# A change to a kernel

A Trainium2 kernel in Tile. Each change is traced through the code before it is run; then its result is given, and at the end why.

## The inputs

From the reference program:

~~~python
D_MODEL = 1024
BATCH = 1
SEQ = 1024
DEPTH = 1
CHUNK = 64
EPS = 1e-6
SSD_EXPAND = 2
SSD_INNER = SSD_EXPAND * D_MODEL
SSD_HEAD_DIM = 64
SSD_HEADS = SSD_INNER // SSD_HEAD_DIM
SSD_GROUPS = 4
SSD_HPG = SSD_HEADS // SSD_GROUPS
SSD_STATE = 128
SSD_CONV = 4
SSD_XBC = SSD_INNER + 2 * SSD_GROUPS * SSD_STATE
SCONV_DIM = D_MODEL
SCONV_K = 3
FFN_HIDDEN = ((8 * D_MODEL + 767) // 768) * 256
IN_SIZES = (SSD_INNER, SSD_XBC, SSD_HEADS, SCONV_DIM, SCONV_DIM, SCONV_DIM, D_MODEL, D_MODEL)
IN_DIM = sum(IN_SIZES)
IN_SPLITS = tuple(int(v) for v in np.cumsum(IN_SIZES)[:-1])
kernel_name = 'hybrid_ssd_shortconv_gated_block'
_drawn_inputs = setup_inputs
def setup_inputs(seed: int = 0) -> dict:
    key = jax.random.key(seed)
    ks = jax.random.split(key, 20)
    f32 = jnp.float32
    def nrm(k, shape, scale):
        return jax.random.normal(k, shape, f32) * scale
    x = jax.random.normal(ks[0], (BATCH, SEQ, D_MODEL), f32)
    dt_init = jnp.exp(jax.random.uniform(ks[5], (DEPTH, SSD_HEADS), f32, np.log(1e-3), np.log(1e-1)))
    dt_bias = dt_init + jnp.log(-jnp.expm1(-dt_init))
    return {
        'x': x,
        'norm_mix_w': 1.0 + nrm(ks[1], (DEPTH, D_MODEL), 0.05),
        'w_in': nrm(ks[2], (DEPTH, D_MODEL, IN_DIM), D_MODEL ** -0.5),
        'ssd_conv_w': nrm(ks[3], (DEPTH, SSD_CONV, SSD_XBC), SSD_CONV ** -0.5),
        'ssd_conv_b': nrm(ks[4], (DEPTH, SSD_XBC), 0.01),
        'dt_bias': dt_bias,
        'a_log': jnp.log(jax.random.uniform(ks[6], (DEPTH, SSD_HEADS), f32, 1.0, 16.0)),
        'd_skip': 1.0 + nrm(ks[7], (DEPTH, SSD_HEADS), 0.1),
        'ssd_norm_w': 1.0 + nrm(ks[8], (DEPTH, SSD_INNER), 0.05),
        'w_ssd_proj': nrm(ks[9], (DEPTH, SSD_INNER, D_MODEL), SSD_INNER ** -0.5),
        'sconv_w': nrm(ks[10], (DEPTH, SCONV_K, SCONV_DIM), SCONV_K ** -0.5),
        'w_sconv_proj': nrm(ks[11], (DEPTH, SCONV_DIM, D_MODEL), SCONV_DIM ** -0.5),
        'w_o': nrm(ks[12], (DEPTH, D_MODEL, D_MODEL), D_MODEL ** -0.5),
        'norm_ffn_w': 1.0 + nrm(ks[13], (DEPTH, D_MODEL), 0.05),
        'w_gate': nrm(ks[14], (DEPTH, D_MODEL, FFN_HIDDEN), D_MODEL ** -0.5),
        'w_up': nrm(ks[15], (DEPTH, D_MODEL, FFN_HIDDEN), D_MODEL ** -0.5),
        'w_down': nrm(ks[16], (DEPTH, FFN_HIDDEN, D_MODEL), FFN_HIDDEN ** -0.5),
        'final_norm_w': 1.0 + nrm(ks[17], (D_MODEL,), 0.05),
    }
def setup_inputs(seed=0):
    import zlib
    import numpy as np
    out = dict(_drawn_inputs(seed))
    spreads = {}
    factors = {'ssd_conv_b': 8.0}
    for name, (base, spread) in spreads.items():
        noise = np.random.default_rng([zlib.crc32(name.encode()), seed]).standard_normal(out[name].shape)
        drawn = base * np.exp(spread * noise) if base else spread * noise
        out[name] = __import__('jax').numpy.asarray(drawn.astype(out[name].dtype))
    for name, factor in factors.items():
        out[name] = (out[name] * factor).astype(out[name].dtype)
    return out
~~~

## The kernel

This version passes the check below. Parts that the changes do not touch are left out, as marked.

~~~python
from contextlib import ExitStack
import concourse.bass as bass
import concourse.tile as tile
from concourse import mybir
from concourse._compat import with_exitstack
from concourse.masks import make_identity, make_upper_triangular
F32 = mybir.dt.float32
F32R = mybir.dt.float32r
AF = mybir.ActivationFunctionType
ALU = mybir.AluOpType
P = 128
S = 1024
D = 1024
KT = D // P
NT = S // P
G = 4
HPG = 8
H = G * HPG
# ... lines 19 to 22 left out
C0 = B0 + G * NS
DT0 = C0 + G * NS
SB0 = DT0 + H
SC0 = SB0 + D
SX0 = SC0 + D
GA0 = SX0 + D
GB0 = GA0 + D
# ... lines 30 to 34 left out
def hybrid_block(ctx: ExitStack, tc: tile.TileContext, x, nmw, w_in, cw, cb, dtb, alog, dsk, snw,
                 wssd, scw, wsc, wo, nfw, wg, wu, wd, fnw, out):
# ... lines 37 to 41 left out
    cp = ctx.enter_context(tc.tile_pool(name="cp", bufs=1))
    pp = ctx.enter_context(tc.tile_pool(name="pp", bufs=NPAGES))
    sp = ctx.enter_context(tc.tile_pool(name="sp", bufs=2))
    sm = ctx.enter_context(tc.tile_pool(name="sm", bufs=8, space=bass.MemoryType.PSUM))
    dr = ctx.enter_context(tc.tile_pool(name="dr", bufs=1, space=bass.MemoryType.DRAM))
# ... lines 47 to 53 left out
        return sm.tile([P, 512], F32, tag="sm", name=nm(s))
    HB = (P, 2, 512)
    def split(src, s, shape, neg=False):
        hi = page(s + "h", shape, F32R)
        lo = page(s + "l", shape, F32R)
        if neg:
            nc.scalar.activation(hi, src, AF.Copy, scale=-1.0)
            nc.vector.scalar_tensor_tensor(lo, src, -1.0, hi.bitcast(F32), op0=ALU.mult, op1=ALU.subtract)
        else:
            nc.scalar.activation(hi, src, AF.Copy)
            nc.vector.tensor_sub(lo, src, hi.bitcast(F32))
# ... lines 65 to 90 left out
    def rows_sq_on(eng, acc, s):
        src, xn, ssq = acc
        i = len(xn)
        t, r = page(s + "n"), src[i]
# ... lines 95 to 99 left out
    def rows_acc(src, s):
        return src, [], sp.tile([P, len(src)], F32, tag="ssq", name=nm(s + "ss"))
    def rows_sq(src, s, engs="aaaa"):
        acc = rows_acc(src, s)
        for e in engs:
            rows_sq_on(e, acc, s)
        return acc
    def rows_scale(src, xn, ssq, act=(), pool=()):
        r = rstd_of(ssq, D, "n")
        for i in range(len(src)):
            if i in pool:
                nc.gpsimd.tensor_scalar(xn[i], src[i], r[:, i:i + 1], 1.0, op0=ALU.mult, op1=ALU.mult)
            elif i in act:
                nc.scalar.activation(xn[i], src[i], AF.Copy, scale=r[:, i:i + 1])
            else:
                nc.vector.tensor_scalar_mul(xn[i], src[i], r[:, i:i + 1])
        return xn
    def fill(rows, raw, half, wcol):
        for k in range(KT):
# ... lines 119 to 122 left out
            for i in range(4):
                nc.tensor.transpose(pt[:, i * P:(i + 1) * P], rows[i][:, k * P:(k + 1) * P], ident)
# ... lines 125 to 130 left out
    class Slab:
        def __init__(self, src, shape, s="w"):
            self.src, self.shape, self.s = src, shape, s
            self.st = self.hl = None
        def load(self):
            if self.st is None:
                self.st = page(self.s + "s", self.shape)
                nc.sync.dma_start(self.st, self.src)
        def split(self):
            if self.hl is None:
                self.load()
# ... lines 142 to 144 left out
    def wslab(w, c0, cols=P, r0=0):
        return Slab(w[r0:r0 + D, c0:c0 + cols].rearrange("(k p) f -> p k f", p=P), (P, KT, cols))
    def wrows(w, r0, n, c0, cols):
        return Slab(w[r0:r0 + n * P, c0:c0 + cols].rearrange("(k p) f -> p k f", p=P), (P, n, cols))
    side = []
    def pump(n=1):
        for _ in range(n):
            while side:
                try:
                    next(side[0])
# ... lines 155 to 161 left out
    def pump_aux():
        while aux:
            try:
                next(aux[0])
# ... lines 166 to 169 left out
    def run(jobs):
        slabs = [j[0] for j in jobs]
        for i, (slab, pe, ev) in enumerate(jobs):
            slab.split()
            for k in range(i + 1, min(i + 1 + LS, len(slabs))):
                slabs[k].split()
            for k in range(i + 1, min(i + 1 + LD, len(slabs))):
                slabs[k].load()
            wh, wl = slab.hl
            slab.hl = None
            ev(pe(wh, wl))
            del wh, wl
    def every(gen):
        for _ in gen:
            pass
    xt = [page("x") for _ in range(NT)]
    wdt_s = sp.tile([P, KT * H], F32, tag="eb", name="wdts").rearrange("p (k h) -> p k h", h=H)
    warm = cp.tile([P, 1], F32, name="warm")
    nc.scalar.activation(warm, epst, AF.Sqrt)
# ... lines 189 to 201 stand in the diff
    d2 = cp.tile([16, 2], F32, name="d2")
# ... lines 203 to 212 stand in the diff
    nmc = cols[:, 96:104]
    nfc = cols[:, 104:112]
    cbc = lambda i: cols[:, 112 + i:113 + i]
    snc = lambda i: cols[:, 136 + i:137 + i]
    scc = lambda k, i: cols[:, 152 + k * 8 + i:153 + k * 8 + i]
# ... lines 218 to 232 stand in the diff
    pac = cp.tile([P, NT, H], F32, name="pac")
    V = nc.vector
    def time_steps(ps):
        a = cp.tile([P, 1], F32, name="a")
        nc.scalar.activation(a, al, AF.Exp)
        V.tensor_scalar_mul(a, a, -1.0)
        t1, t2 = page("ts", (P, 4, 256)), page("ts", (P, 4, 256))
        u, e, r, q, ac = t1[:, 0], t1[:, 1], t1[:, 2], t1[:, 3], t2[:, 0]
        raw = page("tr", (H, S))
        for hf in range(2):
            nc.scalar.activation(raw[:, hf * 512:hf * 512 + 512], ps[hf][:H], AF.Identity, bias=dtbc)
        for i in range(4):
            nc.sync.dma_start(u[32 * i:32 * i + 32, :], raw[:, i * 256:i * 256 + 256])
        nc.gpsimd.memset(ac, 1.0)
# ... lines 247 to 252 stand in the diff
            V.tensor_scalar_add(r, e, 2.0)
            V.reciprocal(r, r)
            yield
            V.tensor_mul(e, e, r)
            V.tensor_mul(q, e, e)
            V.tensor_scalar_mul(r, q, 2.0 / 17)
            yield
            for n in (15, 13, 11, 9, 7, 5, 3):
                V.scalar_tensor_tensor(r, r, 2.0 / n, q, op0=ALU.add, op1=ALU.mult)
                if n in (11, 5):
                    yield
            V.scalar_tensor_tensor(r, r, 2.0, e, op0=ALU.add, op1=ALU.mult)
            V.scalar_tensor_tensor(u, u, 0.0, r, op0=ALU.max, op1=ALU.add)
            yield
            V.tensor_scalar_mul(e, u, a)
            V.tensor_tensor_scan(q, ac, e, 0.0, op0=ALU.mult, op1=ALU.add)
# ... lines 269 to 279 left out
            nc.scalar.activation(e, q, AF.Exp)
            keep(e_d, e)
            yield
            V.tensor_mul(r, r, u)
            yield
            for src, dst in ((u, dtt), (q, pac), (r, wdt)):
                pt = bank("tt")
                for c in range(2):
                    nc.tensor.transpose(pt[:, c * P:(c + 1) * P], src[:, c * P:(c + 1) * P], ident)
                for c in range(2):
                    nc.scalar.activation(dst.rearrange("p (q c) h -> p c q h", c=2)[:, c],
                                         pt[:, c * P:(c + 1) * P].rearrange("p (q h) -> p q h", h=H), AF.Copy)
            yield
        side.append(rest())
    halves, norms, kept = {}, [], {}
# ... lines 295 to 309 stand in the diff
    def prep(j):
        g, c = items[j]
        ab = bufs[j] = page("ab", (P, HPG, P))
        nc.sync.dma_start(ab.rearrange("p h l -> p (h l)"),
                          ac_d[c, g * HPG:g * HPG + HPG].rearrange("h l -> (h l)").partition_broadcast(P))
    def prep_eb(j):
        g, c = items[j]
        if c > 0:
            eb = bufs["e", j] = sp.tile([P, 4, P], F32, tag="eb", name=nm("eb"))
            for i in range(2):
                nc.sync.dma_start(eb[64 * i:64 * i + 64, :, :],
                                  e_d[c, g * HPG:g * HPG + HPG].rearrange("(r j) l -> j r l", j=2)[i].partition_broadcast(64))
    def prep2(j):
        g, c = items[j]
        ab = bufs[j]
# ... lines 325 to 386 left out
    def part2(j):
# ... lines 388 to 393 left out
        state = cur.get("state")
# ... lines 395 to 414 left out
        for r in range(4):
            for i in range(2):
                nc.tensor.matmul(pdg[64 * i:64 * i + 64, r * P:(r + 1) * P], xx[:, 0, 2 * r + i, :],
                                 ab[:, 2 * r + i, :], start=True, stop=True)
        if c > 0:
            V.tensor_add(t, t, pdg)
        for i in range(2):
            o = slice(i * 2 * P, i * 2 * P + 2 * P)
            src = (t if c > 0 else pdg)[:, o].rearrange("p (r l) -> p r l", l=P)
            V.tensor_add(y[i], y[i], src)
        if c % 4 == 3:
            norms.append(norm(g, c // 4, *cur.pop(j // 4)["y"]))
        if j + 2 < len(items):
            prep_eb(j + 2)
    def norm(g, hf, y0, y1):
# ... lines 430 to 437 stand in the diff
        yield
        for y, z in zip(ys, (zs, z)):
            nc.gpsimd.tensor_mul(y, y, z)
        yield
        yield
        sa, sb = page("sa", HB), page("sa", HB)
        nc.scalar.activation(sa, y0, AF.Square)
        nc.scalar.activation(sb, y1, AF.Square)
        yield
        V.tensor_add(sa, sa, sb)
        V.tensor_add(sa[:, 0], sa[:, 0], sa[:, 1])
        yield
        yield
        pq = bank("pq")
        for c in range(4):
            nc.tensor.matmul(pq[:, c:c + 1], sa[:, 0, c * P:(c + 1) * P], ones, start=True, stop=True)
        rs = rstd_of(pq[:, 0:4], INNER // G, "g")
        yield
        yield
        prt = bank("prt")
        nc.tensor.transpose(prt[:4, :P], rs, ident)
        rst = sp.tile([4, P], F32, tag="rst", name=nm("rst"))
        nc.scalar.activation(rst, prt[:4, :P], AF.Copy)
        rd_ = rs_d[2 * g + hf]
        nc.sync.dma_start(rd_, rst)
        rbc = page("rbc", (P, 512))
        nc.sync.dma_start(rbc, rd_.rearrange("c l -> (c l)").partition_broadcast(P))
        yield
        yield
        yield
# ... lines 468 to 477 stand in the diff
        b11, b21 = kept.pop(g)
        b12, b22 = ys
        t1, t2 = page("s1", HB), page("s2", HB)
        for t, a, b, f in ((t1, b11, b12, "T1"), (t2, t1, b22, "T2"), (b12, b12, b22, "T3"), (b21, b21, t2, "T4")):
            V.tensor_add(t, a, b)
            nc.sync.dma_start(yt_d[f][256 * g:256 * g + 256, :].rearrange("(k p) f -> p k f", p=P), t)
            yield
    def scans():
        def step_norms():
            for n in list(norms):
                if next(n, 0) == 0:
                    norms.remove(n)
        def one(f, j):
            f(j)
            step_norms()
# ... lines 493 to 503 left out
                one(part2, j - 1)
                yield
        one(part2, len(items) - 1)
        yield
        while norms:
            step_norms()
            yield
    def conv_silu(i):
        def f(u):
            acc = page("cv")
            nc.scalar.activation(acc, u, AF.Identity, bias=cbc(i), scale=cwc(3, i))
            yield
            for sh in (1, 2, 3):
                V.scalar_tensor_tensor(acc[:, sh:], u[:, :S - sh], cwc(3 - sh, i), acc[:, sh:],
                                       op0=ALU.mult, op1=ALU.add)
                if sh < 3:
# ... lines 520 to 532 stand in the diff
    def conv_sc(j):
        def f(u):
            held[j] = u
            return
            yield
        return f
    def conv_sx(j):
        def f(u):
            sc = held[j]
            V.tensor_mul(sc, u, sc)
            yield
            v = held[j] = page("v")
            nc.scalar.activation(v, sc, AF.Copy, scale=scc(2, j))
            yield
            for sh in (1, 2):
                V.scalar_tensor_tensor(v[:, sh:], sc[:, :S - sh], scc(2 - sh, j), v[:, sh:],
                                       op0=ALU.mult, op1=ALU.add)
                yield
        return f
    def conv_sb(j):
        def f(u):
            v = held.pop(j)
            V.tensor_mul(v, u, v)
            nc.sync.dma_start(v_d[j], v)
            yield
            if j in (5, 7):
                aux.append(v_sums(j - 5))
        return f
    def gate_raw(dst):
        hold = []
        def f(ps, hf):
            if hf == 0:
                hold.append(page("gt"))
            nc.scalar.activation(hold[0][:, hf * 512:hf * 512 + 512], ps, AF.Copy)
            if hf:
                nc.scalar.dma_start(dst, hold.pop())
# ... lines 569 to 571 left out
    B_OF = {1: "B11", 2: "B21", 3: "B22", 4: "T4", 5: "T1", 6: "T2", 7: "T3"}
# ... lines 573 to 577 left out
    def weight_sums(kind, d, pieces):
        for w1, r1, w2, r2, at, n in pieces:
            def blk_of(a, b):
                i, l = (a, b) if kind == "S" else (b, a)
                return ((w1, w2)[l - 1])[(r1, r2)[l - 1]:(r1, r2)[l - 1] + n, (i - 1) * 512:i * 512]
            f = [None] + [d[f"{kind}{i}"][at:at + n, :] for i in range(1, 5)]
            if kind == "S":
# ... lines 585 to 599 left out
    def weight_forms(s, kind, kh):
        return {f"{kind}{i}": dr.tile([kh * P, 576], F32, name=f"{s}_d{i}")[:, 0:512] for i in range(1, 5)}
    FU = FT // 2
    sc_d, ss_d = weight_forms("sc", "S", 4), weight_forms("ss", "S", 8)
    wo_d, w_d = weight_forms("wo", "T", 4), weight_forms("wd", "T", FU)
    vt_d, yt_d = weight_forms("vt", "T", 4), weight_forms("yt", "T", 8)
    def yk(l, k):
        return k // 2 * 4 + 2 * l + k % 2
    def v_sums(k):
        return weight_sums("T", vt_d, [(v_g[0], k * P, v_g[1], k * P, k * P, 256)])
    def all_weight_sums():
        yield from weight_sums("S", sc_d, [(wsc, a, wsc, 512 + a, a, 256) for a in (0, 256)])
        yield from weight_sums("S", ss_d, [(wssd, 512 * g, wssd, 512 * g + 256, 256 * g, 256) for g in range(G)])
        yield from weight_sums("T", wo_d, [(wo, a, wo, 512 + a, a, 256) for a in (0, 256)])
        yield from weight_sums("T", w_d, [(wd, a, wd, FU * P + a, a, n)
# ... lines 615 to 620 left out
    def wfrm(d, f, k, n):
        return lambda t: nc.sync.dma_start(t, d[f][k * P:(k + n) * P, :].rearrange("(k p) f -> p k f", p=P))
    class Chunk:
# ... lines 624 to 627 left out
        def load(self):
            self.raw = []
            for f, of, s in ((self.g.fa, A_OF, "ca"), (self.g.fb, B_OF, "cb")):
                src = f(of[self.n], self.k, self.w)
                if callable(src):
                    t = page(s, (P, self.w, 512))
                    src(t)
                    src = t
                self.raw.append(src)
# ... lines 637 to 644 left out
        def pe(self, m):
# ... lines 646 to 648 left out
            if self.k == 0 and n in (2, 5):
                if m == 0:
                    g.chain["d"] = []
                if m % 2 == 0:
                    g.chain["d"] += [bank("gd"), bank("gd")]
            o = self.bank(m)
            mo = slice(m * P, (m + 1) * P)
            (ah, al), (bh, bl) = self.ops
            for k in range(self.w):
                mmc(o, ah[:, k, mo], al[:, k, mo], bh[:, k, :], bl[:, k, :],
# ... lines 659 to 664 left out
    class Stream:
        def __init__(self, *gemms):
            self.chunks = [c for g in gemms for c in g.chunks]
            self.at = self.ld = self.sp = 0
        def ahead(self, loads, splits):
            while self.ld < min(loads, len(self.chunks)):
                self.chunks[self.ld].load()
                self.ld += 1
# ... lines 673 to 675 left out
        def step(self):
            c = self.chunks[self.at]
            self.at += 1
            self.ahead(self.at + 4, self.at + 2)
# ... lines 680 to 687 left out
    T = {}
    def put(name, pages):
        T[name] = []
        for pg in pages:
            T[name].append(split(pg, "t", HB))
            yield
    def half_b(name, k):
        h, l = T[name][k // 2]
        return h[:, k % 2, :], l[:, k % 2, :]
    class Pair:
# ... lines 698 to 701 left out
        def sums(self, what):
# ... lines 703 to 705 left out
            elif what == "S2":
                self.s2 = page("s2", (P, 4, P))
                V.tensor_sub(self.s2, x[:, 4:8], y[:, 0:4])
            elif what == "S1":
                V.tensor_add(x[:, 0:4], x[:, 0:4], x[:, 4:8])
            elif what == "S4":
# ... lines 712 to 715 left out
        def hi(self, what):
            if what in ("A1", "S4"):
                t = [page("wh", (P, KT, P), F32R), page("wl", (P, KT, P), F32R)]
# ... lines 719 to 731 left out
        def pe(self, n):
            ah, al = self.ops.pop(n)
# ... lines 734 to 738 left out
            for k in range(4):
                bh, bl = half_b(B_OF[n], k)
                mmc(o, ah[:, k], al[:, k], bh, bl, k == 0 and n in (1, 2, 5), k == 3 and n in (2, 3, 4))
        def ev(self, n):
# ... lines 743 to 746 left out
            elif n == 2:
                V.tensor_add(self.u1[:, lo], self.u1[:, lo], self.d)
            elif n == 6:
                nc.scalar.activation(self.u1[:, hi], self.b, AF.Copy)
            elif n == 5:
                self.u2 = page("u")
                nc.scalar.activation(self.u2[:, hi], self.d, AF.Copy)
            elif n == 7:
                V.tensor_add(self.u2[:, hi], self.u2[:, hi], self.b)
            elif n == 3:
# ... lines 757 to 764 left out
    x_pairs = [Pair(XBC0 + i * P, (conv_silu(i), conv_silu(i + 1))) for g in range(G)
# ... lines 766 to 781 left out
    slots = [(p, n) for n in (1, 2, 5, 6, 7, 3, 4) for p in first] + \
# ... lines 783 to 797 left out
    def load_pairs(n):
        while loaded[0] < min(n, len(pairs)):
            pairs[loaded[0]].y.load()
            pairs[loaded[0]].x.load()
# ... lines 802 to 807 left out
    def z_raw(i):
        def f(ps, hf):
            if hf == 0:
                z_held.append((i, page("gt")))
            nc.scalar.activation(z_held[-1][1][:, hf * 512:hf * 512 + 512], ps, AF.Copy)
            if hf and len(z_held) == 3:
                for k, t in z_held:
                    nc.scalar.activation(t, t, AF.Silu)
                    nc.scalar.dma_start(z_d[k], t)
                z_held.clear()
        return f
    direct = [(wslab(w_in, i * P), z_raw(i)) for i in range(10, 16)]
    for j in range(KT):
        direct += [(wslab(w_in, GA0 + j * P), gate_raw(ga_d[j])), (wslab(w_in, GB0 + j * P), gate_raw(gb_d[j]))]
    scan_steps = scans()
    turn, SCAN_STEPS = [0, 0], 2 * G * NT + 1
    def pump_scan(n=1):
        for _ in range(n):
            next(scan_steps, None)
    def direct_hi(slab):
        slab.load()
        slab.hl = page("wh", slab.shape, F32R), page("wl", slab.shape, F32R)
        nc.scalar.activation(slab.hl[0], slab.st, AF.Copy)
    def direct_lo(slab):
        V.tensor_sub(slab.hl[1], slab.st, slab.hl[0].bitcast(F32))
        slab.st = None
    def direct_tile(i):
        slab, ev = direct[i]
        wh, wl = slab.hl
        slab.hl = None
        for hf in range(2):
            ps = bank("pr")
            for k in range(KT):
# ... lines 841 to 850 stand in the diff
                    pump_aux()
                if i + 1 < len(direct) and (hf, k) == (0, 1):
                    direct_hi(direct[i + 1][0])
                if i + 1 < len(direct) and (hf, k) == (0, 7):
                    direct_lo(direct[i + 1][0])
                if i + 2 < len(direct) and (hf, k) == (0, 2):
                    direct[i + 2][0].load()
            ev(ps, hf)
    TO = {1: (0, 0), 2: (0, 0), 6: (0, 1), 5: (1, 1), 7: (1, 1), 3: (0, 1), 4: (1, 0)}
    class Merge:
        def __init__(self, gd, plus):
            self.gd, self.plus = gd, plus
            self.c, self.g = {}, {}
        def first(self, c):
            n = c.n
            if n not in (2, 7, 3, 4):
                return
# ... lines 868 to 875 stand in the diff
        def ev(self, n, m, o):
            i, j = TO[n]
            if n in (1, 6, 5) and m == 0:
                self.c[i, j] = [page("mc", HB) for _ in range(2)]
            if n == 4:
                t = self.g[i, j][m // 2]
                V.scalar_tensor_tensor(t[:, m % 2, :], t[:, m % 2, :], -1.0, o, op0=ALU.mult, op1=ALU.mult)
                self.c[i, j] = self.g[i, j]
            else:
                t = self.c[i, j][m // 2][:, m % 2, :]
                if n in (1, 6, 5):
                    nc.scalar.activation(t, o, AF.Copy, scale=1.0 if i == j else -1.0)
                else:
                    (V.tensor_add if i == j else V.tensor_sub)(t, t, o)
            if m == 3 and n in (2, 7, 3, 4):
                side.append(self.gated(n, i, j))
        def gated(self, n, i, j):
# ... lines 893 to 901 left out
            del self.g[i, j]
            if self.plus is not None:
                yield from self.sums(n)
        def sums(self, n):
            c = self.c
            if n == 3:
                c["S1"], c["S2"] = [page("s1", HB) for _ in range(2)], [page("s2", HB) for _ in range(2)]
                for p in range(2):
                    V.tensor_sub(c["S1"][p], c[0, 1][p], c[1, 1][p])
                    yield
                for p in range(2):
                    V.tensor_sub(c["S2"][p], c["S1"][p], c[0, 0][p])
                    yield
                c["S3"] = c[0, 1]
                for p in range(2):
                    V.tensor_sub(c[0, 1][p], c[0, 0][p], c[0, 1][p])
                    yield
            if n == 4:
                c["S4"] = [page("s4", HB) for _ in range(2)]
# ... lines 921 to 946 stand in the diff
    def fb_o(f, k, n):
        return wfrm(wo_d, f, k, n) if f[0] == "T" else blk(wo, 4 * (int(f[1]) - 1) + k, n, int(f[2]) - 1)
    h1 = [None] * NT
    hn = [None] * NT
    sq1 = cp.tile([P, NT, 2], F32, name="sq1")
    def ev_o(n, m, o):
        i, j = TO[n]
        t = 4 * i + m
        no = slice(j * 512, j * 512 + 512)
        (V.tensor_add if j else V.tensor_sub)(h1[t][:, no], h1[t][:, no], o)
        if n in (2, 3, 7, 4):
            if hn[t] is None:
                hn[t] = page("hn")
            nc.scalar.activation(hn[t][:, no], h1[t][:, no], AF.Square, accum_out=sq1[:, t, j:j + 1])
    def first_o(c):
# ... lines 962 to 965 left out
    def h1_rows(half, act):
# ... lines 967 to 969 left out
        rows = rows_scale([h1[t] for t in ts], [hn[t] for t in ts], s, act=act)
# ... lines 971 to 973 left out
        return rows
    gv = Gemm(4, fa_v, fb_v, ORDER, NEG_A, mv.ev, mv.first)
    gy = Gemm(8, fa_y, fb_y, ORDER, NEG_A, my.ev, my.first)
    go = Gemm(4, fa_o, fb_o, (1, 5, 6, 3, 2, 7, 4), NEG_B, ev_o, first_o)
    ms = Stream(gv, gy, go)
    h1_d = [dr.tile([P, D], F32, name=f"h1_d{i}") for i in range(NT)]
    u_d = [dr.tile([P, FU, 512], F32, name=f"u_d{i}") for i in range(7)]
    U_AT = {"A11": 0, "A12": 1, "A22": 2, "S1": 3, "S2": 4, "S3": 5, "S4": 6}
    def ffn_phase():
        T = {}
        nfn = cp.tile([P, KT], F32, name="nfn")
        V.tensor_scalar_mul(nfn, nfc, -1.0)
        def put(name, pages):
            T[name] = []
            for pg in pages:
                T[name].append(split(pg, "t", HB))
                yield
        def wcol(half, k):
            return (nfn if half == k // 4 else nfc)[:, k:k + 1]
        raw0, raw1 = ([], []), ([], [])
        def first_half():
# ... lines 995 to 997 left out
            yield from fill(rows0, raw0, 0, wcol)
            yield from put("B11", raw0[0])
            yield from put("B21", raw0[1])
        def second_half(rows):
            yield from fill(rows, raw1, 1, wcol)
            t1 = [page("t1", HB) for _ in range(2)]
            for k in range(2):
                V.tensor_add(t1[k], raw1[0][k], raw0[0][k])
# ... lines 1006 to 1008 left out
            raw0[0].clear()
            every(put("T2", t2))
            yield
            every(put("T1", t1))
# ... lines 1013 to 1015 left out
            every(put("T3", raw1[0]))
            yield
            every(put("B22", raw1[1]))
            yield
            for k in range(2):
                V.tensor_sub(raw0[1][k], raw0[1][k], t2[k])
            every(put("T4", raw0[1]))
            yield
        later = []
        def unit(u):
# ... lines 1026 to 1032 left out
            def load(f):
                t = raw[f] = page("ws", (P, 4, 2, P))
                first, second = MADE[f]
                for j, w in enumerate((wg, wu)):
                    nc.sync.dma_start(*block(first, t, j, w))
                if second in raw and second[0] == "S":
                    nc.gpsimd.dma_start(t, raw[second], accum_op=ALU.add)
                elif second is not None:
                    for j, w in enumerate((wg, wu)):
                        nc.gpsimd.dma_start(*block(second, t, j, w), accum_op=ALU.add)
            def prep(n):
                opd[n] = split(raw[A_OF[n]], "w", (P, 4, 2, P))
            def pe(n):
# ... lines 1046 to 1050 left out
                for m in range(2):
                    o = cur["b" if n in (1, 6, 7, 4) else "d"][m]
                    for k in range(4):
                        th, tl = T[B_OF[n]][k // 2]
# ... lines 1055 to 1059 left out
            def ev(n):
                b, d = cur.get("b"), cur.get("d")
# ... lines 1062 to 1065 left out
                elif n == 2:
# ... lines 1067 to 1071 left out
                elif n == 6:
# ... lines 1073 to 1075 left out
                elif n == 5:
# ... lines 1077 to 1079 left out
                elif n == 7:
# ... lines 1081 to 1084 left out
                elif n == 3:
# ... lines 1086 to 1110 left out
            return [(lambda n=n: prep(n), lambda n=n: pe(n), lambda n=n: ev(n)) for n in ORDER], load
# ... lines 1112 to 1137 left out
        weights, rows = early_weights(), first_half()
        while ms.at < len(ms.chunks):
            c = ms.step()
            pump(2)
            if c.n in (6, 3) or c.n == 2:
                next(weights, None)
            for _ in range({(7, 0): 2, (7, 2): 4, (4, 0): 6, (4, 2): 2}.get((c.n, c.k), 0)):
                next(rows, None)
        every(weights)
        every(rows)
# ... lines 1148 to 1154 left out
        for _ in range(4):
            next(gen, None)
        steps[1][2]()
        for _ in range(4):
            next(gen, None)
        steps[7][1]()
        steps[7][2]()
        next(gen, None)
        steps[8][1]()
        next(gen, None)
        steps[8][2]()
        for s in range(2, 6):
            steps[s][1]()
            steps[s][2]()
            next(gen, None)
# ... lines 1170 to 1172 left out
        every(gen)
# ... lines 1174 to 1178 left out
        def fb_d(f, k, n):
            return wfrm(w_d, f, k, n) if f[0] == "T" else blk(wd, FU * (int(f[1]) - 1) + k, n, int(f[2]) - 1)
# ... lines 1181 to 1205 left out
        def finish(ms):
            s = sp.tile([P, len(ms), 1], F32, tag="fss", name=nm("fss"))
            V.tensor_add(s, sq[:, ms[0]:ms[-1] + 1, 0:1], sq[:, ms[0]:ms[-1] + 1, 1:2])
            return rstd2_of(s.rearrange("p a b -> p (a b)"), D, "f")
# ... lines 1210 to 1228 left out
        for i, (_, pe, ev) in enumerate(rest):
            load_to(14 + i)
            while later and next(later[0], 0) == 0:
# ... lines 1232 to 1238 left out
        for gen in later:
            every(gen)
        fb.append(page("fb"))
        while ds.at < len(ds.chunks) - 3:
            q = ds.at
# ... lines 1244 to 1258 left out
        tail = ds.chunks[ds.at:]
# ... lines 1260 to 1271 left out
    first[0].y.load()
    more_loads()
    for p in first[1:]:
        p.y.load()
    nc.sync.dma_start(wdt_s, w_in[:, DT0:DT0 + H].rearrange("(k p) f -> p k f", p=P))
    for p in first:
        p.x.load()
# ... lines 1279 to 1281 left out
    def wdt_split():
        for d in range(2):
            t = sp.tile([P, 512], F32R, tag="st", name=nm("wdt"))
            wdt_hl.append(t[:, 0:KT * H].rearrange("p (k h) -> p k h", h=H))
        nc.scalar.activation(wdt_hl[0], wdt_s, AF.Copy)
        V.tensor_sub(wdt_hl[1], wdt_s, wdt_hl[0].bitcast(F32))
    def steps_pe(hf, part):
        wh, wl = wdt_hl
        if part == 0:
            steps_ps.append(bank("ts"))
        names = ((("B11",), ("B21",)), (("B11", "T1"), ("B22",)))[hf][part]
        todo = [(n, k) for n in names for k in range(4)]
        for j, (n, k) in enumerate(todo):
            bh, bl = half_b(n, k)
            kw = 4 * part + k
            mmc(steps_ps[hf][:H], wh[:, kw, :], wl[:, kw, :], bh, bl, j == 0 and part == 0,
                j == len(todo) - 1 and part == 1)
    a0 = rows_sq(xt[0:4], "x", "avav")
    a1 = rows_acc(xt[4:8], "x")
    del xt
    pc = bank("pc")
# ... lines 1303 to 1309 stand in the diff
        pt = turned[k] = bank("pt")
        for i in range(4):
            nc.tensor.transpose(pt[:, i * P:(i + 1) * P], rows[i][:, k * P:(k + 1) * P], ident)
    def turned_out(raw, k):
        if k % 2 == 0:
            raw[k // 4].append(page("br", HB))
        o, pt = raw[k // 4][-1][:, k % 2, :], turned.pop(k)
        if k % 2 == 0:
            nc.scalar.activation(o, pt, AF.Copy, scale=nmc[:, k:k + 1])
        else:
            V.tensor_scalar_mul(o, pt, nmc[:, k:k + 1])
    p0, p1, p2 = first
    for k in range(4):
        turn_rows(r0, k)
    turned_out(raw0, 0)
    turned_out(raw0, 1)
    p0.hi("A1")
    turned_out(raw0, 2)
    turned_out(raw0, 3)
    p0.lo("A1")
    for k in range(4, 8):
        turn_rows(r0, k)
    every(put("B11", raw0[0]))
    p0.pe(1)
    wdt_split()
    steps_pe(0, 0)
    rows_sq_on("v", a1, "x")
    rows_sq_on("a", a1, "x")
    p1.hi("A1")
    p1.lo("A1")
    p1.pe(1)
    rows_sq_on("v", a1, "x")
    rows_sq_on("a", a1, "x")
    p0.ev(1)
    p2.hi("A1")
    p2.lo("A1")
# ... lines 1346 to 1354 stand in the diff
        V.tensor_scalar_mul(v3, v3, -1.0)
    del a0, r0
    def second_half():
        t1, t2 = [[page("t1", HB) for _ in range(2)] for _ in range(2)]
        for k in range(KT):
            if k % 2 == 0:
                raw1[k // 4].append(page("br", HB))
            turn_rows(r1, k)
            pt = turned.pop(k)
            o = k % 4 // 2, k % 2
            nc.scalar.activation(raw1[k // 4][o[0]][:, o[1], :], pt, AF.Copy, scale=nmc[:, k:k + 1])
            less = (raw0[0] if k < 4 else t1)[o[0]][:, o[1], :]
            V.scalar_tensor_tensor((t1, t2)[k // 4][o[0]][:, o[1], :], pt, nmc[:, k:k + 1], less,
                                   op0=ALU.mult, op1=ALU.subtract)
            if k == 3:
                raw0[0].clear()
                for j in range(2):
                    nc.sync.dma_start(b12_d[j], raw1[0][j])
                every(put("T1", t1))
            yield
        every(put("T2", t2))
        yield
        every(put("B22", raw1[1]))
# ... lines 1378 to 1380 left out
        every(put("T3", raw1[0]))
# ... lines 1382 to 1384 left out
        for k in range(2):
            V.tensor_sub(raw0[1][k], raw0[1][k], t2[k])
        every(put("T4", raw0[1]))
        raw0[1].clear()
# ... lines 1389 to 1391 left out
    for i in range(7 * NF):
# ... lines 1393 to 1395 left out
        for _ in range(turns.get(i, 0)):
            next(gen, None)
# ... lines 1398 to 1405 left out
    every(gen)
    def d_skip_columns():
        V.tensor_copy(rd, d2.unsqueeze(2).to_broadcast([16, 2, 64]))
        pd2 = bank("pd2")
        nc.tensor.transpose(pd2[:, 0:16], rd.rearrange("a b c -> a (b c)"), ident[:16, :16])
        V.tensor_copy(cols[:, 176:192], pd2[:, 0:16])
    sums = all_weight_sums()
    n_slots = len(slots)
    for i in range(7 * NF, n_slots):
        slot(i)
        if i == 7 * NF + 4:
            time_steps(steps_ps)
            del steps_ps[:]
        if i == 7 * NF + 14:
            d_skip_columns()
        make(i)
        load_pairs((i + 11) // 7 + 1)
        pump()
        if i % 3 == 0:
            next(sums, None)
# ... lines 1426 to 1463 stand in the diff
_INS = ['x', 'norm_mix_w', 'w_in', 'ssd_conv_w', 'ssd_conv_b', 'dt_bias', 'a_log', 'd_skip', 'ssd_norm_w',
        'w_ssd_proj', 'sconv_w', 'w_sconv_proj', 'w_o', 'norm_ffn_w', 'w_gate', 'w_up', 'w_down', 'final_norm_w']
_OUTS = [((1, 1024, 1024), 'float32')]
def kernel(**inputs):
    import numpy as _np
    import concourse.bacc as _bacc
    import concourse.tile as _tile
    from concourse import mybir as _mybir
    from concourse.bass_utils import run_bass_kernel_spmd as _run
    nc = _bacc.Bacc("TRN2", target_bir_lowering=False, num_devices=1)
    arrays, args = {}, []
    for name in _INS:
        a = _np.ascontiguousarray(inputs[name])
        arrays[f"in_{name}_dram"] = a
        args.append(nc.dram_tensor(f"in_{name}_dram", a.shape, _mybir.dt.from_np(a.dtype), kind="ExternalInput").ap())
# ... lines 1479 to 1485 left out
~~~

## The check

Each version is built for the chip and then run in the instruction-level simulator with its race detector on. The run must end, and the outputs must be finite and agree with the reference within bounds. A version can fail by a data race, a semaphore race, a deadlock, NaN or inf, wrong values, a read of memory that it has not written, or a refusal by the build. The simulator fills memory that was never written with NaN and refuses most reads of bytes that still belong to an earlier tile. Tile gives a tile its slot at its first write; tiles of one tag take their slots in the order in which the code first writes them, while other ready work may be reordered; a deadlock over slots is found when the kernel is built.

## Change 1, to the kernel above

~~~diff
--- before.py
+++ after.py
@@ -189,13 +189,13 @@
     for i in range(4):
         nc.sync.dma_start(xt[i], x[i * P:(i + 1) * P, :])
     ra = cp.tile([96, P], F32, name="ra")
-    nc.scalar.dma_start(ra, cw[0].rearrange("k (i p) -> (k i) p", p=P))
+    nc.gpsimd.dma_start(ra, cw[0].rearrange("k (i p) -> (k i) p", p=P))
     rb = cp.tile([80, P], F32, name="rb")
-    nc.scalar.dma_start(rb[0:8, :], nmw.rearrange("o (i p) -> (o i) p", p=P))
-    nc.scalar.dma_start(rb[8:16, :], nfw.rearrange("o (i p) -> (o i) p", p=P))
-    nc.scalar.dma_start(rb[16:40, :], cb.rearrange("o (i p) -> (o i) p", p=P))
-    nc.scalar.dma_start(rb[40:56, :], snw.rearrange("o (i p) -> (o i) p", p=P))
-    nc.scalar.dma_start(rb[56:80, :], scw[0].rearrange("k (i p) -> (k i) p", p=P))
+    nc.gpsimd.dma_start(rb[0:8, :], nmw.rearrange("o (i p) -> (o i) p", p=P))
+    nc.gpsimd.dma_start(rb[8:16, :], nfw.rearrange("o (i p) -> (o i) p", p=P))
+    nc.gpsimd.dma_start(rb[16:40, :], cb.rearrange("o (i p) -> (o i) p", p=P))
+    nc.gpsimd.dma_start(rb[40:56, :], snw.rearrange("o (i p) -> (o i) p", p=P))
+    nc.gpsimd.dma_start(rb[56:80, :], scw[0].rearrange("k (i p) -> (k i) p", p=P))
     def more_loads():
         for i in range(4, NT):
             nc.sync.dma_start(xt[i], x[i * P:(i + 1) * P, :])
@@ -203,10 +203,10 @@
     dtbc = cp.tile([H, 1], F32, name="dtbc")
     al = cp.tile([P, 1], F32, name="al")
     def small_loads():
-        nc.sync.dma_start(d2, dsk.rearrange("o (i j) -> (o i) j", j=2))
-        nc.sync.dma_start(dtbc, dtb.rearrange("o h -> h o"))
+        nc.gpsimd.dma_start(d2, dsk.rearrange("o (i j) -> (o i) j", j=2))
+        nc.gpsimd.dma_start(dtbc, dtb.rearrange("o h -> h o"))
         for q in range(4):
-            nc.sync.dma_start(al[32 * q:32 * q + 32, :], alog.rearrange("o h -> h o"))
+            nc.gpsimd.dma_start(al[32 * q:32 * q + 32, :], alog.rearrange("o h -> h o"))
     rd = cp.tile([16, 2, 64], F32, name="rd")
     cols = cp.tile([P, 192], F32, name="cols")
     cwc = lambda k, i: cols[:, k * 24 + i:k * 24 + i + 1]
@@ -218,15 +218,18 @@
     dkc = lambda i: cols[:, 176 + i:177 + i]
     ac_d = dr.tile([NT, H, P], F32, name="ac_d")
     e_d = dr.tile([NT, H, P], F32, name="e_d")
-    xbc_d = [dr.tile([P, S], F32, name=f"xbc_d{i}") for i in range(24)]
-    z_d = [dr.tile([P, S], F32, name=f"z_d{i}") for i in range(16)]
+    xbc_g = [dr.tile([6 * P, S], F32, name=f"xbc_g{i}") for i in range(G)]
+    z_g = [dr.tile([512, S], F32, name=f"z_g{i}") for i in range(G)]
+    z_d = [z_g[i // 4][i % 4 * P:i % 4 * P + P, :] for i in range(16)]
     b12_d = dr.tile([2, P, 2, 512], F32, name="b12_d")
     y_g = [dr.tile([512, S], F32, name=f"y_g{i}") for i in range(G)]
     v_g = [dr.tile([512, S], F32, name=f"v_g{i}") for i in range(2)]
-    y_d = [y_g[i // 4][i % 4 * P:i % 4 * P + P, :] for i in range(16)]
+    xbc_d = [xbc_g[i // 4][(2 + i % 4) * P:(3 + i % 4) * P, :] for i in range(16)] + \
+        [xbc_g[i % 4][i // 4 % 2 * P:i // 4 % 2 * P + P, :] for i in range(16, 24)]
     v_d = [v_g[i // 4][i % 4 * P:i % 4 * P + P, :] for i in range(KT)]
-    ga_d = [dr.tile([P, S], F32, name=f"ga_d{i}") for i in range(KT)]
-    gb_d = [dr.tile([P, S], F32, name=f"gb_d{i}") for i in range(KT)]
+    ga_a, gb_a = dr.tile([D, S], F32, name="ga_a"), dr.tile([D, S], F32, name="gb_a")
+    ga_d = [ga_a[i * P:i * P + P, :] for i in range(KT)]
+    gb_d = [gb_a[i * P:i * P + P, :] for i in range(KT)]
     rs_d = [dr.tile([4, P], F32, name=f"rs_d{i}") for i in range(2 * G)]
     dtt = cp.tile([P, NT, H], F32, name="dtt")
     wdt = cp.tile([P, NT, H], F32, name="wdt")
@@ -247,6 +250,8 @@
         nc.gpsimd.memset(ac.rearrange("h (c l) -> h c l", l=P)[:, :, 0:1], 0.0)
         def rest():
             yield
+            yield
+            yield
             V.scalar_tensor_tensor(e, u, -1.0, u, op0=ALU.mult, op1=ALU.max)
             nc.scalar.activation(e, e, AF.Exp, scale=-1.0)
             yield
@@ -295,15 +300,13 @@
     def want(i, part):
         if i < 2 * G:
             g, o = i // 2, i % 2 * 512
-            bcx = [xbc_d[16 + g], xbc_d[20 + g]] + xbc_d[4 * g:4 * g + 4]
             if part < 2:
                 t = page("bc", (P, 4, 256))
-                for j in range(4):
-                    nc.sync.dma_start(t[:, j, :], bcx[j][:, o + part * 256:o + part * 256 + 256])
+                src = xbc_g[g][0:512, o + part * 256:o + part * 256 + 256]
             else:
                 t = page("x1", HB)
-                for j in range(2):
-                    nc.sync.dma_start(t[:, j, :], bcx[4 + j][:, o:o + 512])
+                src = xbc_g[g][512:768, o:o + 512]
+            nc.sync.dma_start(t, src.rearrange("(j p) l -> p j l", p=P))
             halves[i, part] = t
     items = [(g, c) for g in range(G) for c in range(NT)]
     bufs, cur = {}, {}
@@ -430,8 +433,7 @@
         ys, o = (y0, y1), slice(hf * 512, hf * 512 + 512)
         for i in range(2):
             z = page("z", HB)
-            for r in range(2):
-                nc.sync.dma_start(z[:, r, :], z_d[4 * g + 2 * i + r][:, o])
+            nc.sync.dma_start(z, z_g[g][256 * i:256 * i + 256, o].rearrange("(r p) l -> p r l", p=P))
             if i == 0:
                 zs = z
         yield
@@ -468,10 +470,11 @@
         for r in range(4):
             z = ys[r // 2][:, r % 2]
             V.scalar_tensor_tensor(z, z, snc(4 * g + r), rbc, op0=ALU.mult, op1=ALU.mult)
-            if hf == 0 or r > 1:
-                nc.sync.dma_start(y_d[4 * g + r][:, o], z)
             if r % 2:
                 yield
+                if hf == 0 or r > 1:
+                    nc.sync.dma_start(y_g[g][128 * (r - 1):128 * (r + 1), o].rearrange("(r p) l -> p r l", p=P),
+                                      ys[r // 2])
         if hf == 0:
             kept[g] = ys
             return
@@ -520,13 +523,13 @@
                     yield
             del u
             nc.scalar.activation(acc, acc, AF.Silu)
-            nc.sync.dma_start(xbc_d[i], acc)
+            nc.scalar.dma_start(xbc_d[i], acc)
             yield
         return f
     def silu_z(i):
         def f(u):
             nc.scalar.activation(u, u, AF.Silu)
-            nc.sync.dma_start(z_d[i], u)
+            nc.scalar.dma_start(z_d[i], u)
             yield
         return f
     held = {}
@@ -841,10 +844,8 @@
                 bh, bl = half_b(f"B{k // 4 + 1}{hf + 1}", k % 4)
                 mm3(ps, wh[:, k, :], wl[:, k, :], bh, bl, k == 0, k == KT - 1)
                 turn[0] += 1
-                due = turn[0] * SCAN_STEPS // (len(direct) * 2 * KT - 30)
-                if turn[0] > len(direct) * 2 * KT - 30:
-                    pump_scan(turn[0] % 3 == 0)
-                elif due > turn[1]:
+                due = turn[0] * SCAN_STEPS // (len(direct) * 2 * KT - 4)
+                if due > turn[1]:
                     turn[1] = due
                     pump_scan()
                 if k % 8 == 5:
@@ -868,8 +869,8 @@
             i, j = TO[n]
             if c.k == 0:
                 self.g[i, j] = [page("gt", HB) for _ in range(2)]
-                for m in range(4):
-                    nc.sync.dma_start(self.g[i, j][m // 2][:, m % 2, :], self.gd[4 * i + m][:, j * 512:j * 512 + 512])
+                for m in range(2):
+                    cols_of(self.gd[512 * i + 256 * m:512 * i + 256 * m + 256, :], j, 2)(self.g[i, j][m])
             if c.k == 2:
                 for t in self.g[i, j]:
                     nc.scalar.activation(t, t, AF.Sigmoid)
@@ -921,26 +922,24 @@
                 for p in range(2):
                     V.tensor_add(c["S4"][p], c[1, 0][p], c["S2"][p])
                     yield
-    mv = Merge(gb_d, None)
-    my = Merge(ga_d, mv.c)
+    mv = Merge(gb_a, None)
+    my = Merge(ga_a, mv.c)
     def a_raw(w, at):
         return lambda f, k, n: blk(w, at(int(f[2]) - 1, k), n, int(f[1]) - 1)
     def fa_v(f, k, n):
         return wfrm(sc_d, f, k, n) if f[0] == "S" else a_raw(wsc, lambda l, k: 4 * l + k)(f, k, n)
     def fa_y(f, k, n):
         return wfrm(ss_d, f, k, n) if f[0] == "S" else a_raw(wssd, yk)(f, k, n)
-    def act_blk(d, at):
-        def f(f, k, n):
-            l, j = int(f[1]) - 1, int(f[2]) - 1
-            def ld(t):
-                for i in range(n):
-                    nc.sync.dma_start(t[:, i, :], d[at(l, k) + i][:, j * 512:j * 512 + 512])
-            return ld
-        return f
+    def cols_of(rows, j, n):
+        return lambda t: nc.sync.dma_start(t, rows[:, j * 512:j * 512 + 512].rearrange("(k p) l -> p k l", p=P))
     def fb_v(f, k, n):
-        return wfrm(vt_d, f, k, n) if f[0] == "T" else act_blk(v_d, lambda l, k: 4 * l + k)(f, k, n)
+        if f[0] == "T":
+            return wfrm(vt_d, f, k, n)
+        return cols_of(v_g[int(f[1]) - 1][k * P:(k + n) * P, :], int(f[2]) - 1, n)
     def fb_y(f, k, n):
-        return wfrm(yt_d, f, k, n) if f[0] == "T" else act_blk(y_d, yk)(f, k, n)
+        if f[0] == "T":
+            return wfrm(yt_d, f, k, n)
+        return cols_of(y_g[k // 2][256 * (int(f[1]) - 1):256 * int(f[1]), :], int(f[2]) - 1, n)
     A_IN_C = {"A11": (0, 0), "A12": (1, 0), "A22": (1, 1)}
     def fa_o(f, k, n, now=False):
         return my.c[A_IN_C.get(f, f)][k // 2] if now else None
@@ -1303,7 +1302,7 @@
     nc.tensor.transpose(pc[:, 0:96], ra, ident[:96, :96])
     nc.tensor.transpose(pc[:, 96:176], rb, ident[:80, :80])
     nc.vector.tensor_copy(cols[:, 0:176], pc[:, 0:176])
-    r0 = rows_scale(*a0, act=(2,), pool=(3,))
+    r0 = rows_scale(*a0, act=(3,))
     raw0, raw1 = ([], []), ([], [])
     turned = {}
     def turn_rows(rows, k):
@@ -1346,9 +1345,9 @@
     p2.pe(1)
     for k in range(4, 8):
         turned_out(raw0, k)
+    every(put("B21", raw0[1]))
+    r1 = rows_scale(*a1, act=(3,))
     p1.ev(1)
-    every(put("B21", raw0[1]))
-    r1 = rows_scale(*a1, act=(2,), pool=(3,))
     p2.ev(1)
     for c0, n, m in ((136, 4, 2), (152, 8, 4)):
         v3 = cols[:, c0:c0 + (16 if c0 == 136 else 24)].rearrange("p (a b) -> p a b", b=n)[:, :, 0:m]
@@ -1426,38 +1425,34 @@
         if i % 3 == 1:
             pump_aux()
         left = n_slots - 1 - i
-        if left == 6:
-            direct[0][0].load()
-        if left == 8:
-            pump_scan()
-        if left == 2:
-            direct[1][0].load()
-            direct_hi(direct[0][0])
-            del T["T2"]
-            b12_put = put("B12", b12)
-            next(b12_put)
+        if left in (4, 3, 2):
+            del T[{4: "T2", 3: "T1", 2: "T3"}[left]]
         if left == 9:
             b12 = [page("br", HB) for _ in range(2)]
             for k in range(2):
                 nc.sync.dma_start(b12[k], b12_d[k])
-        if left == 1:
-            every(b12_put)
+        if left == 7:
+            direct[0][0].load()
+        if left == 4:
+            every(put("B12", b12))
+        if left == 3:
+            direct_hi(direct[0][0])
+            direct[1][0].load()
+        if left == 2:
             direct_lo(direct[0][0])
             pump_scan()
     every(sums)
-    for f in ("T1", "T3", "T4"):
-        del T[f]
-    del b12
+    del T["T4"], b12
     for i in range(len(direct)):
         ms.ahead(i - len(direct) + 4, i - len(direct) + 2)
         direct_tile(i)
-    every(scan_steps)
     T.clear()
     while ms.at < len(gv.chunks) + len(gy.chunks):
         if ms.at == len(gv.chunks) + 3:
             while aux:
                 pump_aux()
         ms.step()
+        pump_scan({1: 4, 2: 3, 3: 0, 4: 3}.get(ms.at, 2))
         pump(2)
         pump_aux()
     ffn_phase()
~~~

### Trace

1. The hunks in diff order.
 - `ra`, `rb`, `d2`, `dtbc`, `al` loads: issued from `nc.gpsimd`.
 - DRAM tiles: `xbc_g` (4 × 768 rows), `z_g` (4 × 512), `ga_a`/`gb_a`; old lists become row views; `y_d` goes.
 - `rest()`: two more yields.
 - `want`: one DMA per page.
 - `norm`: `z` load merged; `y_g` store merged and placed after the yield.
 - `conv_silu`, `silu_z` stores: scalar queue.
 - `direct_tile`: scan pacing over 348 turns, no tail rule.
 - `Merge.first`, `fb_v`, `fb_y`: through `cols_of`.
 - `rows_scale`: `act=(3,)`, no pool; `B21` and `r1` moved before `p1.ev(1)`.
 - Last slots: new deletes, `B12` split, loads; `every(scan_steps)` replaced by pumps beside `ms.step()`.

2. Do the row views name the same blocks? Old list for group g: `xbc_d[16+g]`, `xbc_d[20+g]`, then `4g..4g+3`. New: i=16 gives 16//4%2=0, row block 0 of `xbc_g[0]`; i=23 gives 5%2=1, block 1 of `xbc_g[3]`; i=5 gives blocks 3:4 of `xbc_g[1]`. Parts 0 and 1 read rows 0:512, so B, C, x0, x1 into (P,4,256); part 2 reads 512:768, x2 and x3, into (P,2,512). `rearrange("(j p) l -> p j l", p=P)` keeps the partition in dim 0 of the SBUF side. The blocks agree.

3. `z`: rows `256*i` of `z_g[g]` are `z_d[4g+2i]` and its successor, matching `z_g[i // 4][i % 4 * P...]`. `z_d[10..15]` are written by `z_raw` in direct tiles 0 to 5, flushed after tiles 2 and 5, i.e. by turn 96. Group 2's first norm follows item 19, near scan step 40, about turn 210. The writes precede in code order.

4. `norm` stores: at r=1 rows 0:256 from `ys[0]`, at r=3 rows 256:512 from `ys[1]`; the guard `hf == 0 or r > 1` still skips only the hf=1 upper half, which no raw operand of `gy` reads. Placed after the yield, does the store still precede the in-place sums? Yes: `V.tensor_add(t, a, b)` on `b12` or `b21` is in the same generator or a later one, and Tile tracks that write against the DMA's read.

5. `fb_y`: old index `yk(l,k)` = k//2*4+2l+k%2. For k=4, l=1: block 10, which is `y_g[2]` rows 256:512; new gives `y_g[2][256:512]`. Same. `fb_v` gives `v_g[l]` rows k·128 on; same. `Merge.first`: 512i+256m equals blocks 4i+2m and the next; `gd` is now the whole tile, passed as `gb_a`, `ga_a`. `cols_of` is defined after the class but before any call. Shapes are (P,2,512) both sides for n=2; the `Gemm` width is left out, though `if c.k == 2` and the T-form loads fit width 2.

6. Is y written before `gy` loads it, now that `every(scan_steps)` is gone? `direct` has 6+16=22 tiles, 352 turns. At turn 348, due=348·65//348=65; at 352, 352·65//348=65 still. Increments are one at a time since 348/65 is over 5. So 65 nexts, plus one at `left == 2`: 66. The loop body at 493–503 is left out; SCAN_STEPS is 2·32+1=65, and the visible tail yields once after the last `part2`, so that `part2` falls near next 64 or 65.
 Yields in `norm(3,1)`: 1, 2; after the multiply 3, 4; squares 5; adds 6, 7; `pq` 8, 9; `prt`/`rbc` 10, 11, 12; loop 13, 14; forms 15 to 18. It takes step 1 inside the last `one`, and about 2 or 3 by the end of `direct`.
 Pumps in the ms loop accumulate: at=1: 4, at=2: 7, at=3: 7, at=4: 10, then 12, 14, 16, 18 at at=8, 20 at at=9. Eighteen steps are over by at=8.
 `gv` with width 2 has 14 chunks, so `gy` begins at index 14. `self.ahead(self.at + 4, ...)` loads index 14 when at=10; `y_g[3]` is first read at index 17, and the T forms of `yt_d` later. All writes are traced first, by a margin of more than one step.

7. PSUM: eight slots in `sm`. In a `Gemm`, four b banks are held from n=1, and n in (2, 5) takes four more `gd` banks, filling all eight. A `bank("pq")` first written while both are open could wait on a bank that only later chunks free. When do `pq` (step 8) and `prt` (step 10) fall? From step 2 or 3: after at=1 step 6 or 7, after at=2 step 9 or 10. Both are within chunks 0 and 1 (n=1), with four banks free. At at=3, the middle of n=2, the pump is 0. If the last `part2` came one next later, `prt` would be reached at at=4; at at=4 the n=2 banks have been read by `ev`. `norm(3,0)` began about seven `one` calls earlier, so its `prt` lies before or at at=1. The table keeps the bank takers out of the full interval.

8. `kept`: `norm(3,0)` sets `kept[3]` at its step 15, several steps before `norm(3,1)` pops at its own step 15. Holds.

9. Deletes: `del T[...]` follows `slot(i)` at left 4 (T2), 3 (T1), 2 (T3). Does a remaining slot need T2? `B_OF` ties n=5 to T1, 6 to T2, 7 to T3. The last pair takes left 6..0. With the order of the visible first list, n=6 would be at left 3, and the name would be gone. But that list covers only `p in first`; the order of the remaining slots is left out, as is ORDER. `TO` and `if n in (1, 6, 5)` name 1, 2, 6, 5, 7, 3, 4, under which n=6, 5, 7 stand at left 4, 3, 2, exactly the deletes. No printed line refutes this; a residual doubt stays.

10. Pages: `put("B12", b12)` takes four pages after T2 gives four back; `direct_hi` takes two after T1 does. During ms steps the norm's pages sit beside chunk loads, whereas before the scan was drained. NPAGES and chunk frees are left out, so the total cannot be formed.

11. Side queue: two more yields in `rest()`, appended at slot 25 and pumped every slot, over a hundred slots before the first scan next, which itself moves from left 8 to left 2. `ac_d`, `dtt`, `wdt` are traced earlier than their reads.

12. DMAs on `nc.gpsimd` and `nc.scalar` are plain fp32 copies with no cast or transpose mode; the Trainium skill's page on DMA allows plain copies from either, and says queue order does not order dependent DMAs, so ordering rests on Tile's semaphores over the same tiles. `rows_scale` for row 3 now runs as an ACT Copy with a per-partition scale, legal on SBUF. The four `rows_sq_on` of `a1` precede `r1`; `raw0[1]` is complete before `put("B21", ...)`.

13. Weighing: the index changes agree, and the riskiest new access is the `gy` load of `y_g[3]` and `yt_d` without a prior drain, closed by `pump_scan({1: 4, 2: 3, 3: 0, 4: 3}.get(ms.at, 2))` reaching 18 nexts at at=8 against the first load at at=10. Remaining doubts in order are a slot deadlock over pages, then a deleted T name. The forecast is a pass.

Verdict before the run: it passes the check (chance of passing: 80 in 100).

### Result

The version passed the check. It also gave the right result on a Trainium2 chip.

## Why change 1 passed

A near version deadlocked:

~~~text
DeadlockException: Deadlock detected!
Tile pq_1283_8330 (needed by I-8331, InstMatmult from kernel.py::455) is waiting for a slot of tag 'sm' of pool 'sm' (bufs=8); all of that tag's slots are held by gb_1254_8193, gb_1255_8200, gb_1256_8207, gb_1257_8214, gd_1279_8298, gd_1280_8299, gd_1281_8312, gd_1282_8313.
If the tiles on a line above must be live at the same time, raise bufs= for their tag or give some of them another tag.
  line 1477, in kernel: with _tile.TileContext(nc) as tc:
~~~

From that version to this one:

~~~diff
--- before.py
+++ after.py
@@ -1453,5 +1453,5 @@
                 pump_aux()
         ms.step()
-        pump_scan(2)
+        pump_scan({1: 4, 2: 3, 3: 0, 4: 3}.get(ms.at, 2))
         pump(2)
         pump_aux()
~~~

With `every(scan_steps)` gone, the last scan steps run beside `ms.step()`, and the norms still take banks of tag `sm`. That tag has eight slots. In `gv`, the chunk with `self.k == 0` and n=2 opens four `gd` banks while four `gb` banks are held, so from that chunk until the next one all eight are taken.

In `norm`, `pq` is taken on the eighth `next` and `prt` on the tenth. In the near version `pump_scan(2)` gave 2, 4 and 6 nexts after `ms.at` 1, 2 and 3. Its message shows `pq_1283` waiting, numbered just after `gd_1282`, with four `gb` and four `gd` as holders. `pq` was therefore likely asked for in the pump at 3, which puts the last norm two or three nexts in when the loop began. The chunk that would release `gd` is written later.

`pump_scan({1: 4, 2: 3, 3: 0, 4: 3}.get(ms.at, 2))` gives 4, 7, 7 and 10. From a start of two or three nexts, `pq` falls at 2. `prt` falls at 4 after the second chunk of that product, or, from a start of three, at 2. Neither falls at 3. The slot rule is in the message and in Tile's first-write allocation; the counts come from the code.

The trace in hindsight. The forecast was right, and step 7 decided it: it named the full interval and the zero at 3.

Its "From step 2 or 3: after at=1 step 6 or 7, after at=2 step 9 or 10" is right. The near message likely fixes the start at 2 or 3, giving 6 or 7, then 9 or 10. So "Both are within chunks 0 and 1 (n=1)" need not hold: from a start of 2, `prt` comes at 4.

Step 6 says "loads index 14 when at=10". `self.ahead(self.at + 4, ...)` loads up to index 13 there; 14 comes at 11. Step 13 repeats the load "at at=10". The margin only grows.

Steps 5 and 6 guessed the `Gemm` width, step 9 the slot order, and step 10 could not total the pages. The pass settles these for the build and the simulator.

To carry over. When a drain is replaced by steps pumped beside a matmul stream, count on which step each PSUM bank is first taken, and check that none falls where the stream already holds every slot of that tag.
